# A change to a kernel

A Trainium2 kernel in Tile. Each change is traced through the code before it is run; then its result is given, and at the end why.

## The inputs

From the reference program:

~~~python
D_MODEL = 1024
BATCH = 1
SEQ = 512
DEPTH = 2
DEC_BATCH = 8
DEC_SEQ = 1
PAST_LEN = 1024
PAGE_SIZE = 128
D_FF = 2816
CONV_CH = D_MODEL // 2
CONV_A_WIDTH = 31
LRU_CH = D_MODEL // 2
LRU_BLOCKS = 8
LRU_BLOCK = LRU_CH // LRU_BLOCKS
CONV_B_WIDTH = 4
LRU_C = 8.0
ATT_HEADS = 8
ATT_HD = 64
ATT_VD = 2 * ATT_HD
N_MEM = 256
XATT_HEADS = 4
XATT_HD = D_MODEL // XATT_HEADS
Q_BLOCK = 128
N_EVEN = (DEPTH + 1) // 2
N_ODD = DEPTH // 2
EPS = 1e-6
NEG_INF = -1e30
kernel_name = 'hybrid_conformer_rglru_diffattn_step'
~~~

The reference program's inputs, by name, type and shape:

~~~text
x_prompt: float32 [1, 512, 1024]
x_sample: float32 [8, 1, 1024]
state_conv_a: float32 [1, 8, 30, 512]
state_conv_b: float32 [1, 8, 3, 512]
state_lru: float32 [1, 8, 512]
cache_k: float32 [1, 80, 128, 8, 128]
cache_v: float32 [1, 80, 128, 8, 128]
cache_mem_k: float32 [2, 8, 256, 4, 256]
cache_mem_v: float32 [2, 8, 256, 4, 256]
page_table: int32 [8, 8]
mem_prompt: float32 [1, 256, 1024]
ffn1_g: float32 [2, 1024]
ffn1_w_in: float32 [2, 1024, 5632]
ffn1_w_out: float32 [2, 2816, 1024]
mix_g: float32 [2, 1024]
even_w_in: float32 [1, 1024, 2048]
conv_a_w: float32 [1, 31, 512]
conv_a_b: float32 [1, 512]
conv_a_ln_g: float32 [1, 512]
conv_a_ln_b: float32 [1, 512]
conv_b_w: float32 [1, 4, 512]
conv_b_b: float32 [1, 512]
lru_w_a: float32 [1, 8, 64, 64]
lru_b_a: float32 [1, 512]
lru_w_x: float32 [1, 8, 64, 64]
lru_b_x: float32 [1, 512]
lru_lambda: float32 [1, 512]
even_w_out: float32 [1, 1024, 1024]
attn_w_in: float32 [1, 1024, 3072]
lam_q1: float32 [1, 64]
lam_k1: float32 [1, 64]
lam_q2: float32 [1, 64]
lam_k2: float32 [1, 64]
attn_subln_g: float32 [1, 128]
attn_w_out: float32 [1, 1024, 1024]
xattn_g: float32 [2, 1024]
xattn_w_q: float32 [2, 1024, 1024]
xattn_w_kv: float32 [2, 1024, 2048]
xattn_w_out: float32 [2, 1024, 1024]
ffn2_g: float32 [2, 1024]
ffn2_w_in: float32 [2, 1024, 5632]
ffn2_w_out: float32 [2, 2816, 1024]
final_g: float32 [1024]
~~~

## The kernel

This version passes the check below. Parts that the changes do not touch are left out, as marked.

~~~python
import math
from contextlib import ExitStack
import concourse.bass as bass
import concourse.tile as tile
from concourse import mybir
from concourse.masks import make_identity
F32 = mybir.dt.float32
R32 = mybir.dt.float32r
BF16 = mybir.dt.bfloat16
I32 = mybir.dt.int32
AF = mybir.ActivationFunctionType
OP = mybir.AluOpType
AX = mybir.AxisListType
P = 128
D = 1024
KT = 8
T = 512
NS = 8
TT = T + NS
FF = 2816
FT = FF // P
# ... lines 22 to 24 left out
WB = 2
# ... lines 26 to 41 left out
def f32(ap):
    return ap.bitcast(F32)
def halves(ap, n):
    return ap.rearrange("p (s n) -> p s n", s=2, n=n)
class Weights:
    def __init__(self, nc, raw_pool, split_pool, plan, ahead_raw=4, ahead_split=2):
        self.nc, self.raw_pool, self.split_pool, self.plan = nc, raw_pool, split_pool, plan
        self.ahead_raw, self.ahead_split = ahead_raw, ahead_split
        self.raw, self.parts = {}, {}
        self.n_raw = self.n_split = self.at = 0
    def _load(self, i):
        src, nk = self.plan[i][1:3]
        t = self.raw_pool.tile([P, KT, P], F32, name="wraw", tag="wraw")
        self.nc.sync.dma_start(t[:, :nk, :], src)
        self.raw[i] = t
    def _split(self, i):
        nk, whole = self.plan[i][2:]
        raw = self.raw.pop(i)
        if whole:
            self.parts[i] = raw
            return
        hi = self.split_pool.tile([P, KT, P], R32, name="whi", tag="whi")
        lo = self.split_pool.tile([P, KT, P], R32, name="wlo", tag="wlo")
        self.nc.scalar.copy(hi[:, :nk], raw[:, :nk])
        self.nc.vector.tensor_sub(lo[:, :nk], raw[:, :nk], f32(hi[:, :nk]))
        self.parts[i] = (hi, lo)
    def load(self):
        while self.n_raw < min(len(self.plan), self.at + 1 + self.ahead_raw):
            self._load(self.n_raw)
            self.n_raw += 1
    def prime(self, ahead=None):
        self.load()
        while self.n_split < min(len(self.plan), self.at + 1 + (self.ahead_split if ahead is None else ahead)):
            self._split(self.n_split)
            self.n_split += 1
    def next(self, key):
        assert self.plan[self.at][0] == key, (self.plan[self.at][0], key)
        self.prime()
        hl = self.parts.pop(self.at)
        self.at += 1
        return hl
class Background:
    def __init__(self):
        self.gens, self.rate, self.budget, self.busy = [], 0.0, 0.0, False
    def add(self, gen):
        self.gens.append(gen)
    def step(self):
        self.busy = True
        c = None
        while self.gens and c is None:
            try:
                c = next(self.gens[0])
            except StopIteration:
                self.gens.pop(0)
        self.busy = False
        return c
    def tick(self, us):
        if self.busy:
            return
        if not self.gens:
            self.budget = 0.0
            return
        self.budget += us * self.rate
        while self.budget > 0:
            c = self.step()
            if c is None:
                self.budget = 0.0
                return
            self.budget -= c
    def drain(self):
        while self.step() is not None:
            pass
class Filler:
    def __init__(self):
        self.gens, self.credit = [], 0.0
    def add(self, gen):
        self.gens.append(gen)
    def one(self):
        while self.gens:
            try:
                return next(self.gens[0])
            except StopIteration:
                self.gens.pop(0)
        return None
    def fill(self, us):
        self.credit += us
        while self.credit > 0:
            c = self.one()
            if c is None:
# ... lines 131 to 133 left out
    def until(self, cond):
        while not cond():
            assert self.one() is not None
    def all(self):
        while self.one() is not None:
            pass
def build(tc, a, outs):
    nc = tc.nc
    (o_yp, o_ys, o_pca, o_pcb, o_plru, o_pk, o_pv, o_pmk, o_pmv,
     o_sca, o_scb, o_slru, o_sk, o_sv) = outs
    ctx = ExitStack()
    V, S, G, PE = nc.vector, nc.scalar, nc.gpsimd, nc.tensor
    bg = Background()
    cst = ctx.enter_context(tc.tile_pool(name="cst", bufs=1))
    res = ctx.enter_context(tc.tile_pool(name="res", bufs=1))
    acts = ctx.enter_context(tc.tile_pool(name="acts", bufs=AB))
    wrawp = ctx.enter_context(tc.tile_pool(name="wrawp", bufs=4))
    wspl = ctx.enter_context(tc.tile_pool(name="wspl", bufs=WB))
    psp = ctx.enter_context(tc.tile_pool(name="psp", bufs=4, space=bass.MemoryType.PSUM))
    drp = ctx.enter_context(tc.tile_pool(name="drp", bufs=1, space=bass.MemoryType.DRAM))
    tmp = ctx.enter_context(tc.tile_pool(name="tmp", bufs=TB))
    def ps():
        return psp.tile([P, 2, 512], F32, name="ps", tag="ps")
    def t2(name="t2"):
        return tmp.tile([P, TT], F32, name=name, tag="t2")
    plan = []
    def wsrc(w, r0, nk, c0):
        return w[r0:r0 + nk * P, c0:c0 + P].rearrange("(k p) c -> p k c", p=P)
    def unit(key, w, r0, nk, c0, whole=False):
# ... lines 163 to 180 stand in the diff
    for i in range(8, 16):
        unit(("z", i), a["even_w_in"][0], 0, KT, i * P)
    plan_sq("kv0", a["xattn_w_kv"][0], 16, whole=True)
    plan_sq("mo0", a["even_w_out"][0], 2)
    plan_sq("kv1", a["xattn_w_kv"][1], KV1_EARLY, whole=True)
# ... lines 186 to 193 stand in the diff
    for h in range(KT):
        unit(("ak", h), a["attn_w_in"][0], 0, KT, D + h * P)
        unit(("av", h), a["attn_w_in"][0], 0, KT, 2 * D + h * P)
        for o in kv1_of.get(h, ()):
            unit(("kv1", o), a["xattn_w_kv"][1], 0, KT, o * P, True)
    plan_sq("mo1", a["attn_w_out"][0])
    plan_sq("xq1", a["xattn_w_q"][1])
    plan_sq("xo1", a["xattn_w_out"][1])
    plan_ffn("f2_1", a["ffn2_w_in"][1], a["ffn2_w_out"][1], CHUNKS_LAST)
    ws = Weights(nc, wrawp, wspl, plan)
# ... lines 204 to 209 left out
    xT = [res.tile([P, TT], F32, name=f"x{k}") for k in range(KT)]
# ... lines 211 to 214 left out
    def gcol(which, l, k):
        base = {"ffn1": 0, "mix": 16, "xattn": 32, "ffn2": 48, "final": 64}[which]
        c = base + l * 8 + k
        return gains[:, c:c + 1]
    caB = prmB[:, 0:4]
    lnG = prmB[:, 4:8]
    lnB = prmB[:, 8:12]
    cbB = prmB[:, 12:16]
    lbA = prmB[:, 16:20]
    lbX = prmB[:, 20:24]
    lamT = prmB[:, 24:28]
# ... lines 226 to 239 stand in the diff
                if len(self.act) == k:
                    self.act.append((acts.tile([P, TT], R32, name="ah", tag="ah"),
                                     acts.tile([P, TT], R32, name="al", tag="al")))
                ah, al = self.act[k]
                g = gcol(self.which, self.l, k)
                S.activation(ah[:, c0:c1], x, AF.Copy, scale=g)
                V.scalar_tensor_tensor(al[:, c0:c1], x, g, f32(ah[:, c0:c1]), op0=OP.mult, op1=OP.subtract)
        def square(self, k, c0=0, c1=TT):
            x = xT[k][:, c0:c1]
            if k == 0:
                S.activation(self.ss[:, c0:c1], x, AF.Square)
            else:
                sq = t2("sq")
                S.activation(sq[:, c0:c1], x, AF.Square)
                V.tensor_add(self.ss[:, c0:c1], self.ss[:, c0:c1], sq[:, c0:c1])
        def rstd(self, c0=0, c1=TT):
            if (c0, c1) not in self.done and (0, TT) not in self.done:
                todo = [r for r in ((0, T), (T, TT)) if r not in self.done and c0 <= r[0] and r[1] <= c1]
                if len(todo) == 2:
                    todo = [(0, TT)]
                for r in todo:
                    self._finish(*r)
                    self.done.add(r)
                self.done.add((c0, c1))
            return self._rstd[:, c0:c1]
        def _finish(self, c0, c1):
            n = (c1 - c0) // 2
            p = ps()
            for s in range(2):
                PE.matmul(p[:, s, :n], ones, self.ss[:, c0 + s * n:c0 + (s + 1) * n], start=True, stop=True)
            sd = t2("sd")
            S.activation(halves(sd[:, c0:c1], n), p[:, :, :n], AF.Sqrt, bias=eps_t, scale=1.0 / D)
            V.reciprocal(self._rstd[:, c0:c1], sd[:, c0:c1])
    H2 = TT // 2
    def mmq(p, hl, act, j, n, first, last):
        hi, lo = hl
        ah, al = act
        for m, (w, x) in enumerate(((hi, ah), (hi, al), (lo, ah))):
            for s in range(2):
                PE.matmul(p[:, s, :n], w[:, j, :], x[:, s * n:(s + 1) * n],
                          start=first and m == 0, stop=last and m == 2)
        us = 6 * n / 2340.0
        bg.tick(us)
        return us
    def mm3(p, hl, act, n, ks=None):
        ks = list(range(len(act)) if ks is None else ks)
        for j, k in enumerate(ks):
            mmq(p, hl, act[k], k, n, j == 0, j == len(ks) - 1)
    def mm3_gen(p, hl, act, n):
        for k in range(len(act)):
            yield mmq(p, hl, act[k], k, n, k == 0, k == len(act) - 1)
    def new_pair():
        return (acts.tile([P, TT], R32, name="ah", tag="ah"), acts.tile([P, TT], R32, name="al", tag="al"))
    def split(src, c0=0, c1=TT):
        hi, lo = new_pair()
        S.copy(hi[:, c0:c1], src[:, c0:c1])
        V.tensor_sub(lo[:, c0:c1], src[:, c0:c1], f32(hi[:, c0:c1]))
        return hi, lo
    split_act = []
    def split_psum(p, n):
        hi, lo = new_pair()
        split_act.append(S.copy(halves(hi[:, :2 * n], n), p[:, :, :n]))
        V.tensor_sub(halves(lo[:, :2 * n], n), p[:, :, :n], halves(f32(hi[:, :2 * n]), n))
        return hi, lo
    def scaled(p, rstd, name, out=None):
        n = rstd.shape[-1] // 2
# ... lines 306 to 311 stand in the diff
            cols = T if lag and ci < LAG else TT
            n = cols // 2
            if lag and ci == LAG:
                lag()
            hs = []
            for f in range(f0, f0 + nf):
                pg = ps()
                mm3(pg, ws.next((tag, "g", f)), act, n)
                pu = ps()
                mm3(pu, ws.next((tag, "u", f)), act, n)
                g = scaled(pg, nrm.rstd(0, cols), "g")
                S.activation(g[:, :cols], g[:, :cols], AF.Silu)
                u = scaled(pu, nrm.rstd(0, cols), "u")
                V.tensor_mul(u[:, :cols], g[:, :cols], u[:, :cols])
                hs.append(split(u, 0, cols))
            last = ci == len(chunks) - 1
            for o in range(KT):
                p = ps()
                mm3(p, ws.next((tag, "o", f0, o)), hs, n)
                x = halves(xT[o][:, :cols], n)
                V.scalar_tensor_tensor(x, p[:, :, :n], 0.5, x, op0=OP.mult, op1=OP.add)
                if last:
                    post(o)
    def to_rows(srcs, dst):
        for c, s in enumerate(srcs):
            n = s.shape[-1]
            PE.transpose(dst[:n, c // 4, (c % 4) * P:(c % 4 + 1) * P], s, ident)
    def row_scale(nrm, out, mult):
        r = nrm.rstd(0, TT) if (0, TT) in nrm.done else nrm.rstd(0, T)
# ... lines 341 to 343 left out
        V.tensor_scalar(out, p[:, 0, :].rearrange("p (t c) -> p t c", t=4)[:, :, 0], mult, None, op0=OP.mult)
# ... lines 345 to 347 left out
    def mem_kv(l, memT, pool, units):
        pend = None
        def finish(o, kv, p):
# ... lines 351 to 353 left out
            S.copy(kvt, p[:, 1, :256].rearrange("p (t c) -> p t c", t=2))
            c = (o % 8) * P
            if o < 8:
                nc.sync.dma_start(scrK[l][o * P:(o + 1) * P, :], kv)
                dst = o_pmk[l, 0].rearrange("t h d -> t (h d)")
            else:
                nc.sync.dma_start(scrV[l].rearrange("(t p) d -> p t d", p=P)[:, :, c:c + P], kvt)
                dst = o_pmv[l, 0].rearrange("t h d -> t (h d)")
            nc.sync.dma_start(dst.rearrange("(t p) d -> p t d", p=P)[:, :, c:c + P], kvt)
        for o in units:
            p = ps()
            w = ws.next((f"kv{l}", o))
            for k in range(KT):
                PE.matmul(p[:, 0, :256], w[:, k, :], memT[:, k, :], start=k == 0, stop=k == KT - 1)
                bg.tick(0.43)
                if k == 2 and pend:
                    finish(*pend)
                    pend = None
                yield 0.43
            kv = pool.tile([P, 256], F32, name="kv", tag="kv", bufs=1)
            S.copy(kv, p[:, 0, :256])
# ... lines 375 to 381 stand in the diff
            S.dma_start(rg[16 * n:16 * n + r], src.rearrange("(r c) -> r c", c=P))
        xin = []
        for tb in range(4):
            xi = sp.tile([P, D], F32, name=f"xin{tb}")
            nc.sync.dma_start(xi, a["x_prompt"][0, tb * P:(tb + 1) * P, :])
            xin.append(xi)
        xis = sp.tile([NS, D], F32, name="xis")
        S.dma_start(xis, a["x_sample"][:, 0, :])
        ws.load()
        pg = ps()
        PE.transpose(pg[:, 0, :72], rg, ident[:72, :72])
        for k in range(KT):
            PE.transpose(pg[:, 1, k * NS:(k + 1) * NS], xis[:, k * P:(k + 1) * P], ident[:NS, :NS])
        V.tensor_copy(gains, pg[:, 0, :72])
        for k in range(KT):
            S.copy(xT[k][:, T:], pg[:, 1, k * NS:(k + 1) * NS])
        n0 = Norm("ffn1", 0)
        px = [ps() for _ in range(4)]
        for tb in range(4):
            for k in range(KT):
                PE.transpose(px[k // 2][:, k % 2, tb * P:(tb + 1) * P], xin[tb][:, k * P:(k + 1) * P], ident)
        ws.prime(0)
        for k in range(KT):
            e = (V.tensor_copy if k // 2 % 2 == 0 else S.copy)(xT[k][:, :T], px[k // 2][:, k % 2, :])
            n0.parts(k)
        with tc.issue_after(e.ins):
# ... lines 408 to 423 stand in the diff
            pg = ps()
            PE.transpose(pg[:, 0, :45], rb, ident[:45, :45])
            PE.transpose(pg[:, 0, 64:188], rc, ident[:124, :124])
            PE.transpose(pg[:, 0, 192:224], rh, ident[:32, :32])
            V.tensor_copy(prmB, pg[:, 0, :45])
            V.tensor_copy(cw.rearrange("p t i -> p (t i)"), pg[:, 0, 64:188])
            V.tensor_copy(h0T.rearrange("p b i -> p (b i)"), pg[:, 0, 192:224])
            yield 0.1
# ... lines 432 to 438 stand in the diff
        def big(tag):
            return acts.tile([P, TT], F32, name="big" + tag, tag=tag)
        with tc.tile_pool(name="mix0", bufs=1) as mp:
            us = mp.tile([P, 4, NS, W_A], F32, name="us")
            rs = mp.tile([P, 4, NS, 4], F32, name="rs")
            ue = mp.tile([P, 4, 30 + T], F32, name="ue")
            re = mp.tile([P, 4, 3 + T], F32, name="re")
# ... lines 446 to 452 left out
            for nm in ("lru_w_a", "lru_w_x"):
# ... lines 454 to 458 left out
                gh = mp.tile([P, 4, P], R32, name=nm + "h")
                gl = mp.tile([P, 4, P], R32, name=nm + "l")
                S.copy(gh, gw)
                V.tensor_sub(gl, gw, f32(gh))
                gws.append((gh, gl))
# ... lines 464 to 467 left out
            def prep():
                for i in range(4):
                    p = ps()
                    for q in range(2):
                        PE.transpose(p[:, 0, q * 120:(q + 1) * 120], hist[:, q, i * P:(i + 1) * P], ident[:120, :120])
                    V.tensor_copy(us[:, i, :, 0:30], p[:, 0, :240].rearrange("p (b t) -> p b t", t=30))
                    yield 0.4
                p = ps()
                for i in range(4):
                    PE.transpose(p[:, 0, i * 24:(i + 1) * 24], histb[:, i * P:(i + 1) * P], ident[:24, :24])
                V.tensor_copy(rs[:, :, :, 0:3], p[:, 0, :96].rearrange("p (i b t) -> p i b t", i=4, t=3))
                yield 0.4
                for kk in range(0, KT, 2):
                    p = ps()
                    for j in range(2):
                        for tb in range(2):
                            PE.transpose(p[:, j, tb * P:(tb + 1) * P], mem[:, tb, (kk + j) * P:(kk + j + 1) * P], ident)
                    S.copy(memT[:, kk:kk + 2, :], p[:, :, :256])
                    yield 0.7
            memT = mp.tile([P, KT, 256], F32, name="memT")
            acc, mix = [big("ah") for _ in range(4)], [None] * 8
            prod = mp.tile([P, NS, W_A], F32, name="prod")
            def conv(ii):
                for i in ii:
                    S.activation(acc[i][:, :T], ue[:, i, 0:T], AF.Identity, scale=cw[:, 0, i:i + 1],
                                 bias=caB[:, i:i + 1])
                for t in range(1, W_A):
                    for i in ii:
                        V.scalar_tensor_tensor(acc[i][:, :T], ue[:, i, t:t + T], cw[:, t, i:i + 1], acc[i][:, :T],
                                               op0=OP.mult, op1=OP.add)
                        yield 0.6
                for i in ii:
                    V.tensor_mul(prod, us[:, i], cw[:, None, :, i].to_broadcast([P, NS, W_A]))
                    V.reduce_sum(acc[i][:, T:], prod, axis=AX.X)
                    V.tensor_scalar(acc[i][:, T:], acc[i][:, T:], caB[:, i:i + 1], None, op0=OP.add)
                    yield 0.9
            bg.rate = 0.4
            bg.add(prep())
            for i in range(4):
                pv = ps()
                mm3(pv, ws.next(("z", i)), act, H2)
                val = scaled(pv, nrm.rstd(), "val")
                pgt = ps()
                mm3(pgt, ws.next(("z", 4 + i)), act, H2)
                gt = scaled(pgt, nrm.rstd(), "gt")
# ... lines 513 to 515 left out
                if i == 1:
                    bg.add(conv((0, 1)))
            bg.rate = R_M
            for i in range(4):
                p = ps()
                mm3(p, ws.next(("z", 8 + i)), act, H2)
                t = scaled(p, nrm.rstd(), "br")
                S.copy(re[:, i, 3:], t[:, :T])
                S.copy(rs[:, i, :, 3], t[:, T:])
            ch = mp.tile([P, 4], F32, name="ch")
            cc = mp.tile([P, 4], F32, name="cc")
            def decay():
                sm = mp.tile([P, 5, 4], F32, name="sm")
                e_, z_, z2_, ac, rl = (sm[:, j, :] for j in range(5))
                V.tensor_scalar(rl, lamT, -1.0, 0.0, op0=OP.mult, op1=OP.max)
                V.scalar_tensor_tensor(e_, lamT, -1.0, lamT, op0=OP.mult, op1=OP.min)
                S.activation(e_, e_, AF.Exp)
                V.tensor_scalar(z_, e_, 2.0, None, op0=OP.add)
# ... lines 534 to 537 left out
                for m in (15, 13, 11, 9, 7, 5, 3, 1):
                    V.tensor_mul(ac, ac, z2_)
                    V.tensor_scalar(ac, ac, 1.0 / m, None, op0=OP.add)
                    yield 0.3
                V.tensor_mul(ac, ac, z_)
                V.scalar_tensor_tensor(rl, ac, 2.0, rl, op0=OP.mult, op1=OP.add)
                V.tensor_scalar(ch, rl, 4.0, None, op0=OP.mult)
                V.tensor_scalar(cc, rl, -8.0, None, op0=OP.mult)
                yield 0.3
            ge = [big("ah") for _ in range(4)]
            hl = mp.tile([P, 4, 1 + NS], F32, name="hl")
            def lru():
                yield from decay()
                xr = [big("al") for _ in range(4)]
                gr = [big("ah") for _ in range(4)]
                gi = [big("al") for _ in range(4)]
                for i in range(4):
                    S.activation(xr[i][:, :T], re[:, i, 0:T], AF.Identity, scale=cbW[:, i:i + 1], bias=cbB[:, i:i + 1])
                    V.tensor_scalar(xr[i][:, T:], rs[:, i, :, 0], cbW[:, i:i + 1], cbB[:, i:i + 1],
                                    op0=OP.mult, op1=OP.add)
                for i0 in (0, 2):
# ... lines 559 to 566 left out
                    for i in (i0, i0 + 1):
                        xh, xl = split(xr[i])
# ... lines 569 to 600 left out
            def norm_a():
                def channel_mean(src):
                    s1 = t2("cm")
# ... lines 604 to 644 left out
            bg.drain()
# ... lines 646 to 653 left out
            bg.drain()
# ... lines 655 to 696 left out
    class Pages:
        def __init__(self, pool, bufs):
            self.slots, self.k, self.loads, self.t = [(pool, bufs)] * bufs, 0, [], {}
            self.n = self.at = 0
# ... lines 701 to 704 left out
        def add(self, loads):
# ... lines 706 to 708 left out
        def next(self):
            while self.n < min(len(self.loads), self.at + len(self.slots)):
                pool, bufs = self.slots[self.k]
                self.k = (self.k + 1) % len(self.slots)
                t = pool.tile([P, D], F32, name="page", tag="pg", bufs=bufs)
                self.loads[self.n](t)
                self.t[self.n] = t
                self.n += 1
            t = self.t.pop(self.at)
            self.at += 1
            return t
# ... lines 720 to 729 left out
        for o, (_, nk) in enumerate(units):
# ... lines 731 to 794 left out
    def xattn_sample(l, qs, pool, dst, pages):
        qd = rows_to_dram(qs, pool, f"qxd{l}")
        yield 1.0
        sc = pool.tile([P, 2, 32], F32, name="xsc", tag="xsc", bufs=1)
# ... lines 799 to 849 left out
    class XHead:
        def __init__(self, l, pool, h, q, rs16):
            self.l, self.pool, self.h, self.q, self.rs16 = l, pool, h, q, rs16
            kr = pool.tile([P, 2, 256], F32, name="kvr", tag="kvr", bufs=2)
            nc.sync.dma_start(kr, scrK[l].rearrange("(f p) t -> p f t", p=P)[:, 2 * h:2 * h + 2, :])
            self.kp = pool.tile([P, 2, 2, 256], R32, name="kvs", tag="kvs", bufs=4)
            S.copy(self.kp[:, 0], kr)
            V.tensor_sub(self.kp[:, 1], kr, f32(self.kp[:, 0]))
            vr = pool.tile([P, 2, 256], F32, name="kvr", tag="kvr", bufs=2)
            nc.sync.dma_start(vr, scrV[l].rearrange("(t p) d -> p t d", p=P)[:, :, h * 256:(h + 1) * 256])
            self.vp = pool.tile([P, 2, 2, 256], R32, name="kvs", tag="kvs", bufs=4)
            S.copy(self.vp[:, 0], vr)
            V.tensor_sub(self.vp[:, 1], vr, f32(self.vp[:, 0]))
        def scores(self):
            p = ps()
            for qb in range(4):
                dst = p[:, qb // 2, (qb % 2) * 256:(qb % 2 + 1) * 256]
# ... lines 867 to 877 left out
            for qb in range(4):
                S.activation(pr[:, qb, :], pv[:, qb, :], AF.Exp, bias=st[:, 1, qb:qb + 1],
                             scale=self.rs16[:, qb:qb + 1], accum_out=st[:, 2, qb:qb + 1])
            V.reciprocal(st[:, 3], st[:, 2])
            for qb in range(4):
                V.tensor_scalar(pr[:, qb, :], pr[:, qb, :], st[:, 3, qb:qb + 1], None, op0=OP.mult)
            bg.tick(2.6)
        def weights(self):
# ... lines 886 to 889 left out
            self.wh = self.pool.tile([P, 2, T], R32, name="wTh", tag="wTh", bufs=1)
            self.wl = self.pool.tile([P, 2, T], R32, name="wTl", tag="wTl", bufs=1)
            S.copy(self.wh, pt)
            V.tensor_sub(self.wl, pt, f32(self.wh))
            bg.tick(0.9)
        def values(self):
# ... lines 896 to 904 left out
            for dt in range(2):
                hi, lo = new_pair()
                S.copy(hi[:, :T], po[:, dt, :])
                V.tensor_sub(lo[:, :T], po[:, dt, :], f32(hi[:, :T]))
                out.append((hi, lo))
            bg.tick(2.6)
            return out
    class OutProj:
        def __init__(self, tag, O, post):
            self.tag, self.O, self.post, self.early = tag, O, post, []
        def start(self):
            self.early = [(ps(), ws.next((self.tag, o))) for o in range(2)]
            for k in range(KT):
                for o in range(2):
                    while len(self.O) <= k:
# ... lines 920 to 922 left out
        def finish(self):
            for o in range(KT):
                if o < 2:
                    p = self.early[o][0]
                else:
                    p = ps()
                    mm3(p, ws.next((self.tag, o)), self.O, 256)
                x = halves(xT[o][:, :T], 256)
                V.tensor_add(x, p[:, :, :256], x)
                self.post(o, 0, T)
    def xattn(l, nrm, nnext, pool, cols, on_q, extra, first):
        act, n = nrm.act, cols // 2
# ... lines 935 to 937 left out
        def proj(h):
            pair = []
            for f in (2 * h, 2 * h + 1):
                p = ps()
                yield from mm3_gen(p, ws.next((f"xq{l}", f)), act, n)
                if f == 0:
                    nrm.rstd(0, cols)
                pair.append(split_psum(p, n))
                on_q(f, p)
            q[h] = pair
        for h in range(4):
            if h < first:
                for _ in proj(h):
                    pass
            else:
                fl.add(proj(h))
        O = []
        op = OutProj(f"xo{l}", O, nnext.tile_)
        extra(fl)
        fl.add(op.start())
        fl.fill(2.7)
        row_scale(nrm, rs16, 1.0 / 16)
        heads = []
        for h in range(5):
            if h < 4:
                fl.until(lambda: h in q)
                heads.append(XHead(l, pool, h, q.pop(h), rs16))
# ... lines 965 to 973 left out
    def xattn0(nrm, nnext):
        with tc.tile_pool(name="xa0", bufs=2) as pool:
            qs = pool.tile([P, KT, NS], F32, name="qs", tag="qs", bufs=1)
            os_ = pad32(pool, "pad")
            def on_q(f, p):
                V.tensor_mul(qs[:, f, :], p[:, 1, H2 - NS:H2], nrm.rstd()[:, T:])
            pages = Pages(pool, PGB0)
            wo = sq_units(a["xattn_w_out"][0])
            pages.add(mem_loads(0) + unit_loads(wo))
            def chain():
                yield from xattn_sample(0, qs, pool, os_, pages)
                p = yield from small_linear(os_, wo, pool, pages)
                for k in range(KT):
                    V.tensor_add(xT[k][:, T:], xT[k][:, T:], p[:, k, :])
                    nnext.tile_(k, T, TT)
                yield 1.0
            def extra(fl):
                def g():
                    bg.add(chain())
                    yield 0.0
                fl.add(g())
            bg.rate = R_X0
            xattn(0, nrm, nnext, pool, TT, on_q, extra, XF0)
            bg.drain()
# ... lines 998 to 1005 stand in the diff
    comb = cst.tile([64, 32], F32, name="comb")
    V.tensor_add(comb, ident[:64, 0:32], ident[:64, 32:64])
    ind = cst.tile([P, 2], F32, name="ind")
    V.memset(ind, 0.0)
    for m in range(2):
        V.memset(ind[64 * m:64 * m + 64, m:m + 1], 1.0)
    idx = cst.tile([P, 64], I32, name="idx")
    lamc = cst.tile([P, 4], F32, name="lamc")
    gsub = cst.tile([P, 1], F32, name="gsub")
    V.tensor_scalar(gsub, sublnG, 1.0 - LAM_INIT, None, op0=OP.mult)
    with tc.tile_pool(name="l1c", bufs=1) as lp:
        jp = lp.tile([P, P], F32, name="jp")
        G.iota(jp, pattern=[[1, P]], base=0, channel_multiplier=-1, allow_small_or_imprecise_dtypes=True)
        V.tensor_scalar(maskb, jp, 0.0, NEG, op0=OP.is_gt, op1=OP.mult)
# ... lines 1020 to 1022 left out
        G.dma_start(pti, a["page_table"].rearrange("b j -> (b j)")[None, :].to_broadcast([P, 64]))
        ptf = lp.tile([P, 64], F32, name="ptf")
        V.tensor_copy(ptf, pti)
        V.tensor_scalar(idx, ptf, 128.0, pr_, op0=OP.mult, op1=OP.add)
        lq = lp.tile([P, 4, 64], F32, name="lq")
        for j, nm in enumerate(("lam_q1", "lam_k1", "lam_q2", "lam_k2")):
            G.dma_start(lq[:, j, :], a[nm].to_broadcast([P, 64]))
        for j in range(2):
            V.tensor_mul(lq[:, 2 * j, :], lq[:, 2 * j, :], lq[:, 2 * j + 1, :])
            V.reduce_sum(lamc[:, j:j + 1], lq[:, 2 * j, :], axis=AX.X)
        S.activation(lamc[:, 0:2], lamc[:, 0:2], AF.Exp)
        V.tensor_sub(lamc[:, 2:3], lamc[:, 1:2], lamc[:, 0:1])
        V.tensor_scalar(lamc[:, 2:3], lamc[:, 2:3], -LAM_INIT, None, op0=OP.add)
        V.memset(lamc[0:32, 3:4], 1.0)
# ... lines 1037 to 1044 stand in the diff
        kc = a["cache_k"][0].rearrange("n p h d -> (n p) (h d)")
        vc = a["cache_v"][0].rearrange("n p h d -> (n p) (h d)")
        def pload(src, b, j):
            def f(t):
                G.indirect_dma_start(out=t, out_offset=None, in_=src,
                                     in_offset=bass.IndirectOffsetOnAxis(ap=idx[:, b * 8 + j:b * 8 + j + 1], axis=0))
            return f
        att = pool.tile([P, KT, NS], F32, name="atts", tag="atts", bufs=1)
        pn = pool.tile([P, KT, NS], F32, name="pn", tag="pn", bufs=1)
        order = []
        for g in range(2):
            bj = [(b, j) for b in range(4 * g, 4 * g + 4) for j in range(8)]
            order.append(bj)
        seq = [("k", 0)] * 32 + [("k", 1)] * K1
        nk, nv = 32 - K1, 32
        while nk or nv:
            if nk:
                seq.append(("k", 1))
                nk -= 1
            for _ in range(V_PER_K):
                if nv:
                    seq.append(("v", 0))
                    nv -= 1
        seq += [("v", 1)] * 32
        its = {(c, g): iter(order[g]) for c in "kv" for g in range(2)}
        pages.add([pload(kc if x[0] == "k" else vc, *next(its[x])) for x in seq])
        page_order()
        w_all = [None, None]
        def k_steps(g):
            sc = pool.tile([P, 8, 64], F32, name="sc", tag="sc", bufs=2)
            def reduce(b, j, pr):
                V.reduce_sum(sc[:, j, :].rearrange("p (m h b) -> p h m b", m=2, h=8)[:, :, :, b % 4],
                             pr.rearrange("p (h m d) -> p h m d", h=8, m=2), axis=AX.X)
            for b, j in order[g]:
                if j == 0:
                    bq = pool.tile([P, D], F32, name="bq", tag="bq")
                    G.dma_start(bq, qd[b:b + 1, :].to_broadcast([P, D]))
                kt = pages.next()
# ... lines 1083 to 1087 left out
            w_all[g] = sc
        def softmax(g):
            sc = w_all[g]
            p = ps()
            for j in range(8):
                PE.transpose(p[:64, j // 4, (j % 4) * P:(j % 4 + 1) * P], sc[:, j, :], ident)
# ... lines 1094 to 1105 left out
            V.tensor_scalar(nm_, mx, -0.125, None, op0=OP.mult)
            yield 1.6 * C_T
            pm = pool.tile([64, 2, 512], F32, name="pm", tag="pr", bufs=PRB)
            S.activation(pm, p[:64], AF.Exp, bias=nm_, scale=0.125, accum_out=l_)
            S.activation(pnew, snew, AF.Exp, bias=nm_, scale=0.125)
# ... lines 1111 to 1114 left out
            V.tensor_scalar(pm, pm, r_, None, op0=OP.mult)
# ... lines 1116 to 1120 left out
            PE.matmul(p[:, 1, 0:32], pnew.to_broadcast([64, P]), comb, start=True, stop=True)
# ... lines 1122 to 1124 left out
            S.copy(w[:, :8], pv[:, :, :32])
            S.copy(w[:, 8], p[:, 1, 0:32])
# ... lines 1127 to 1129 left out
        def v_steps(g):
# ... lines 1131 to 1134 left out
            for b, j in order[g]:
                jj = b % 4
                vt = pages.next()
                for h in range(8):
                    c = 32 * (h % 4)
                    PE.matmul(p[c:c + 1, h // 4, jj * P:(jj + 1) * P],
                              w[:, j, h * 4 + jj:h * 4 + jj + 1], vt[:, h * P:(h + 1) * P],
                              start=(j == 0 and jj == 0), stop=(j == 7), skip_group_check=True,
# ... lines 1143 to 1149 left out
        held = 0.0
        for x in seq:
            if x == ("v", 0) and count[x] == 0:
                while not ready():
                    yield 0.5
                yield from softmax(0)
                yield next(steps[x])
            if x == ("v", 1) and count[x] == 0:
                yield from softmax(1)
                yield next(steps[x])
            c = next(steps[x])
# ... lines 1161 to 1182 left out
    def layer1(nrm, nx, nf, sp):
# ... lines 1184 to 1209 left out
        for f0, nf_ in CHUNKS_LAST[:LAG]:
# ... lines 1211 to 1229 left out
        with tc.tile_pool(name="at1", bufs=2) as pool:
# ... lines 1231 to 1294 left out
            O = []
# ... lines 1296 to 1299 left out
            wt, state = {}, {}
            def blks(t, qb):
                return t[:, qb:3 * min(qb, 2) + qb + 1:3, :]
            def A(h, qb):
# ... lines 1304 to 1328 left out
            def B(h, qb):
                if qb == 0:
                    for part in "hl":
                        wt[part] = pool.tile([P, 10, P], R32, name="wt" + part, tag="wt" + part, bufs=1)
# ... lines 1333 to 1344 left out
            def C(h):
# ... lines 1346 to 1355 left out
            def E(h):
# ... lines 1357 to 1361 left out
                hi, lo = new_pair()
# ... lines 1363 to 1390 left out
        with tc.tile_pool(name="xa1", bufs=2) as pool, tc.tile_pool(name="pgx", bufs=2) as px:
# ... lines 1392 to 1395 left out
        def lag():
            bg.drain()
# ... lines 1398 to 1423 left out
    nf = Norm("ffn2", 1)
    nl = Norm("final", 0, hilo=False)
    with ExitStack() as ctx2:
        sp = ctx2.enter_context(tc.tile_pool(name="smp", bufs=2))
        lag, pages = layer1(nmix, nx, nf, sp)
        pages.more(ctx2.enter_context(tc.tile_pool(name="late", bufs=2)), PGL)
        bg.rate = R_F
        calls = []
        xg = []
        def post(o):
            if not calls:
                bg.drain()
                calls.append(1)
            xg.append(acts.tile([P, TT], F32, name="xg", tag="ah"))
            if o < KT - 1:
                nl.tile_(o)
                e = S.activation(xg[o], xT[o], AF.Copy, scale=gcol("final", 0, o))
                if o == 1:
                    with tc.issue_after(e.ins):
                        S.preload_act_table_set("sqrt_and_others")
            else:
                V.tensor_scalar(xg[o], xT[o], gcol("final", 0, o), None, op0=OP.mult)
        ffn("f2_1", nf, post, CHUNKS_LAST, lag)
    with tc.tile_pool(name="fin", bufs=2) as pool:
# ... lines 1448 to 1453 left out
        def sums(src, first):
# ... lines 1455 to 1493 left out
def kernel(**inputs):
# ... lines 1495 to 1503 left out
    outs = [nc.dram_tensor(f"out_{i}_dram", shape, mybir.dt.from_np(_np.dtype(dtype)), kind="ExternalOutput").ap()
# ... lines 1505 to 1509 left out
    return tuple(g.reshape(s).astype(d, copy=False) for g, (s, d) in zip(got, _OUTS))
~~~

## The check

Each version is built for the chip and then run in the instruction-level simulator with its race detector on. The run must end, and the outputs must be finite and agree with the reference within bounds. A version can fail by a data race, a semaphore race, a deadlock, NaN or inf, wrong values, a read of memory that it has not written, or a refusal by the build. The simulator fills memory that was never written with NaN and refuses most reads of bytes that still belong to an earlier tile. Tile gives a tile its slot at its first write; tiles of one tag take their slots in the order in which the code first writes them, while other ready work may be reordered; a deadlock over slots is found when the kernel is built. The race detector takes semaphore waits and drains, with what follows from them, as order. Queue order serves between TensorE's matmuls and transposes, except in the row-tile case below; on another engine it does not order a compute instruction's write after an earlier compute instruction's read, whatever the distance. It also counts as data races, when nothing orders them, two engines on one PSUM bank and 32-partition quadrant, reads included; two matmuls from different row tiles of one tiling mode into one bank and quadrant; and two Pool instructions in which different Q7 cores both read or both write the same 16 partitions, the cores being counted from each operand's start partition. A wait on an engine's compute instruction covers its earlier compute instructions. Most reads of SBUF or PSUM bytes last written under another tensor's name are refused, padding included.

## Change 1, to the kernel above

~~~diff
--- before.py
+++ after.py
@@ -163,18 +163,20 @@
         plan.append((key, wsrc(w, r0, nk, c0), nk, whole))
     CHUNKS = [(0, 8), (8, 8), (16, 6)]
     CHUNKS_LAST = [(16, 6), (0, 8), (8, 8)]
+    PLAIN = {"f1_0": (0, 1, 8, 16), "f2_0": (0, 1, 8, 16), "f1_1": (0, 8, 16)}
     LAG = 2
-    def plan_ffn(tag, win, wout, chunks=CHUNKS):
+    def plan_ffn(tag, win, wout, chunks=CHUNKS, plain=None):
         for f0, nf in chunks:
             for f in range(f0, f0 + nf):
-                unit((tag, "g", f), win, 0, KT, f * P)
-                unit((tag, "u", f), win, 0, KT, FF + f * P)
+                whole = plain is not None and f not in plain
+                unit((tag, "g", f), win, 0, KT, f * P, whole)
+                unit((tag, "u", f), win, 0, KT, FF + f * P, whole)
             for o in range(KT):
                 unit((tag, "o", f0, o), wout, f0 * P, nf, o * P)
     def plan_sq(tag, w, n=KT, o0=0, whole=False):
         for o in range(o0, n):
             unit((tag, o), w, 0, KT, o * P, whole)
-    plan_ffn("f1_0", a["ffn1_w_in"][0], a["ffn1_w_out"][0])
+    plan_ffn("f1_0", a["ffn1_w_in"][0], a["ffn1_w_out"][0], plain=PLAIN["f1_0"])
     for i in range(4):
         unit(("z", i), a["even_w_in"][0], 0, KT, i * P)
         unit(("z", 4 + i), a["even_w_in"][0], 0, KT, (4 + i) * P)
@@ -186,8 +188,8 @@
     plan_sq("mo0", a["even_w_out"][0], KT, 2)
     plan_sq("xq0", a["xattn_w_q"][0])
     plan_sq("xo0", a["xattn_w_out"][0])
-    plan_ffn("f2_0", a["ffn2_w_in"][0], a["ffn2_w_out"][0])
-    plan_ffn("f1_1", a["ffn1_w_in"][1], a["ffn1_w_out"][1])
+    plan_ffn("f2_0", a["ffn2_w_in"][0], a["ffn2_w_out"][0], plain=PLAIN["f2_0"])
+    plan_ffn("f1_1", a["ffn1_w_in"][1], a["ffn1_w_out"][1], plain=PLAIN["f1_1"])
     plan_sq("aq", a["attn_w_in"][0])
     kv1_of = {h: range(KV1_EARLY + (16 - KV1_EARLY) * (h - 1) // 7, KV1_EARLY + (16 - KV1_EARLY) * h // 7)
               for h in range(1, KT)}
@@ -226,14 +228,16 @@
     cbW = prmB[:, 28:44]
     sublnG = prmB[:, 44:45]
     class Norm:
-        def __init__(self, which, l, hilo=True):
-            self.which, self.l, self.hilo = which, l, hilo
+        def __init__(self, which, l, hilo=True, seven=None):
+            self.which, self.l, self.hilo, self.seven = which, l, hilo, seven
             self.act, self.done = [], set()
             self.ss = res.tile([P, TT], F32, name="ssum", tag="ssum", bufs=1)
             self._rstd = res.tile([P, TT], F32, name="rstd", tag="rstd", bufs=1)
         def tile_(self, k, c0=0, c1=TT):
             self.parts(k, c0, c1)
             self.square(k, c0, c1)
+            if self.seven and k % 2:
+                self.seven.operands(self, k // 2)
         def parts(self, k, c0=0, c1=TT):
             x = xT[k][:, c0:c1]
             if self.hilo:
@@ -306,6 +310,154 @@
         t = t2(name) if out is None else out
         V.tensor_mul(halves(t[:, :2 * n], n), p[:, :, :n], halves(rstd, n))
         return t
+    class Seven:
+        def __init__(self, pool):
+            self.pool = pool
+            self.T = {}
+        def operands(self, nrm, j):
+            e, o = xT[2 * j], xT[2 * j + 1]
+            ge, go = (gcol(nrm.which, nrm.l, k) for k in (2 * j, 2 * j + 1))
+            sc = self.pool.tile([P, 5, H2], F32, name="tsc", tag="tsc")
+            xo = t2("xo")
+            S.activation(sc[:, 0::4, :], e.rearrange("p (s n) -> p s n", s=2), AF.Copy, scale=ge)
+            S.activation(xo, o, AF.Copy, scale=go)
+            b22 = xo[:, H2:]
+            V.tensor_sub(sc[:, 0, :], sc[:, 4, :], sc[:, 0, :])
+            V.tensor_sub(sc[:, 1:3, :], sc[:, 0::4, :], b22[:, None, :].to_broadcast([P, 2, H2]))
+            V.tensor_add(sc[:, 3, :], xo[:, :H2], sc[:, 1, :])
+            hi = self.pool.tile([P, 4, H2], R32, name="th", tag=f"th{j}")
+            lo = self.pool.tile([P, 4, H2], R32, name="tl", tag=f"tl{j}")
+            S.copy(hi, sc[:, :4])
+            V.tensor_sub(lo, sc[:, :4], f32(hi))
+            self.T[j] = (hi, lo)
+        def prep(self, tag, f, out):
+            g = ws.next((tag, "g", f))
+            u = ws.next((tag, "u", f))
+            a11, a12 = g[:, 0::2, :], g[:, 1::2, :]
+            a21, a22 = u[:, 0::2, :], u[:, 1::2, :]
+            def pair(tag, pool, shape, bufs=None):
+                kw = {} if bufs is None else {"bufs": bufs}
+                return tuple(pool.tile(shape, R32, name=tag[0] + x, tag=tag[1] + x, **kw) for x in ("hi", "lo"))
+            s12 = self.pool.tile([P, 2, 4, P], F32, name="sums", tag="sums", bufs=2)
+            V.tensor_add(s12[:, 0], a21, a22)
+            yield
+            V.tensor_sub(s12[:, 1], a11, s12[:, 0])
+            gh, gl = (wspl.tile([P, KT, P], R32, name=x, tag=x) for x in ("whi", "wlo"))
+            S.copy(gh[:, :4], g[:, :4])
+            yield
+            S.copy(gh[:, 4:], g[:, 4:])
+            V.tensor_sub(gl, g, f32(gh))
+            yield
+            h12, l12 = pair("ss", self.pool, [P, 2, 4, P], 3)
+            S.copy(h12[:, 0], s12[:, 0])
+            S.copy(h12[:, 1], s12[:, 1])
+            V.tensor_sub(l12, s12, f32(h12))
+            yield
+            s43 = self.pool.tile([P, 2, 4, P], F32, name="sums", tag="sums", bufs=2)
+            V.tensor_add(s43[:, 0], a12, s12[:, 1])
+            yield
+            V.tensor_sub(s43[:, 1], a21, a11)
+            h43, l43 = pair("ss", self.pool, [P, 2, 4, P], 3)
+            S.copy(h43[:, 0], s43[:, 0])
+            yield
+            S.copy(h43[:, 1], s43[:, 1])
+            V.tensor_sub(l43, s43, f32(h43))
+            yield
+            h22, l22 = pair("ww", self.pool, [P, 4, P], 2)
+            S.copy(h22, a22)
+            V.tensor_sub(l22, a22, f32(h22))
+            out.update(a11=(gh[:, 0::2, :], gl[:, 0::2, :]), a12=(gh[:, 1::2, :], gl[:, 1::2, :]), a22=(h22, l22),
+                       s1=(h12[:, 0], l12[:, 0]), s2=(h12[:, 1], l12[:, 1]),
+                       s4=(h43[:, 0], l43[:, 0]), s3=(h43[:, 1], l43[:, 1]))
+        def product(self, dst, w, ops, first):
+            for j in range(4):
+                xh, xl = ops(j)
+                for m, (wt, x) in enumerate(((w[0], xh), (w[0], xl), (w[1], xh))):
+                    PE.matmul(dst[:, :H2], wt[:, j, :], x, start=first and j == 0 and m == 0,
+                              stop=j == 3 and m == 2, skip_group_check=True)
+            bg.tick(12 * H2 / 2340.0)
+        def run(self, nrm, w, step, before):
+            def b(k, s):
+                return lambda j: tuple(x[:, s * H2:(s + 1) * H2] for x in nrm.act[2 * j + k])
+            def t(i):
+                return lambda j: tuple(x[:, i, :] for x in self.T[j])
+            pa = ps()
+            A, B = pa[:, 0], pa[:, 1]
+            g, u = t2("g"), t2("u")
+            r = nrm.rstd()
+            self.product(A, w["a11"], b(0, 0), True)
+            step()
+            before()
+            S.copy(g[:, :H2], A[:, :H2])
+            self.product(B, w["s1"], t(0), True)
+            step()
+            S.copy(u[:, H2:], B[:, :H2])
+            self.product(A, w["s2"], t(1), False)
+            step()
+            S.copy(g[:, H2:], A[:, :H2])
+            self.product(B, w["s4"], b(1, 1), False)
+            step()
+            self.product(A, w["s3"], t(2), False)
+            S.copy(u[:, :H2], A[:, :H2])
+            V.tensor_add(g[:, H2:], g[:, H2:], B[:, :H2])
+            step()
+            pc = ps()
+            C = pc[:, 0]
+            self.product(C, w["a12"], b(1, 0), True)
+            V.tensor_add(u[:, H2:], u[:, :H2], u[:, H2:])
+            step()
+            self.product(A, w["a22"], t(3), False)
+            V.tensor_add(g[:, :H2], g[:, :H2], C[:, :H2])
+            V.tensor_mul(g, g, r)
+            S.activation(g, g, AF.Silu)
+            step()
+            def rest():
+                V.tensor_mul(u[:, :H2], g[:, :H2], A[:, :H2])
+                V.tensor_mul(u[:, H2:], g[:, H2:], u[:, H2:])
+                return split(u)
+            return rest
+    def ffn7(tag, nrm, post, seven, chunks=CHUNKS):
+        plain = PLAIN[tag]
+        for ci, (f0, nf) in enumerate(chunks):
+            hs, after = [], []
+            def rest():
+                while after:
+                    hs.append(after.pop(0)())
+            w = None
+            for f in range(f0, f0 + nf):
+                nxt, todo = {}, iter(())
+                def step():
+                    next(todo, None)
+                if f in plain:
+                    pg = ps()
+                    mm3(pg, ws.next((tag, "g", f)), nrm.act, H2)
+                    wu = ws.next((tag, "u", f))
+                    if f + 1 < f0 + nf and f + 1 not in plain:
+                        todo = seven.prep(tag, f + 1, nxt)
+                    pu = ps()
+                    for _ in mm3_gen(pu, wu, nrm.act, H2):
+                        step()
+                    g = scaled(pg, nrm.rstd(), "g")
+                    S.activation(g, g, AF.Silu)
+                    u = t2("u")
+                    V.tensor_mul(halves(u, H2), halves(g, H2), pu[:, :, :H2])
+                    hs.append(split(u))
+                else:
+                    if f + 1 < f0 + nf:
+                        todo = seven.prep(tag, f + 1, nxt)
+                    after.append(seven.run(nrm, w, step, rest))
+                for _ in todo:
+                    pass
+                w = nxt
+            rest()
+            r = nrm.rstd()
+            for o in range(KT):
+                p = ps()
+                mm3(p, ws.next((tag, "o", f0, o)), hs, H2)
+                t = scaled(p, r, "t")
+                V.scalar_tensor_tensor(xT[o], t, 0.5, xT[o], op0=OP.mult, op1=OP.add)
+                if ci == len(chunks) - 1:
+                    post(o)
     def ffn(tag, nrm, post, chunks=CHUNKS, lag=None):
         act = nrm.act
         for ci, (f0, nf) in enumerate(chunks):
@@ -375,7 +527,13 @@
             pend = (o, kv, p)
         if pend:
             finish(*pend)
-    with tc.tile_pool(name="start", bufs=1) as sp:
+    with ExitStack() as ctx1:
+        sp = ctx1.enter_context(tc.tile_pool(name="start", bufs=1))
+        rb = sp.tile([45, P], F32, name="rb")
+        rc = sp.tile([124, P], F32, name="rc")
+        rh = sp.tile([32, P], F32, name="rh")
+        ctx2 = ExitStack()
+        sp = ctx2.enter_context(tc.tile_pool(name="xin", bufs=1))
         rg = sp.tile([72, P], F32, name="rg")
         for n, (nm, r) in enumerate((("ffn1_g", 16), ("mix_g", 16), ("xattn_g", 16), ("ffn2_g", 16), ("final_g", 8))):
             src = a[nm] if nm == "final_g" else a[nm].rearrange("l d -> (l d)")
@@ -408,16 +566,14 @@
             ws.prime(1)
         for k in range(KT):
             n0.square(k)
-        rb = sp.tile([45, P], F32, name="rb")
+        ctx2.close()
         r = 0
         for nm in ("conv_a_b", "conv_a_ln_g", "conv_a_ln_b", "conv_b_b", "lru_b_a", "lru_b_x", "lru_lambda"):
             G.dma_start(rb[r:r + 4], a[nm][0].rearrange("(r c) -> r c", c=P))
             r += 4
         G.dma_start(rb[28:44], a["conv_b_w"][0].rearrange("t (r c) -> (t r) c", c=P))
         G.dma_start(rb[44:45], a["attn_subln_g"])
-        rc = sp.tile([124, P], F32, name="rc")
         G.dma_start(rc, a["conv_a_w"][0].rearrange("t (r c) -> (t r) c", c=P))
-        rh = sp.tile([32, P], F32, name="rh")
         G.dma_start(rh, a["state_lru"][0].rearrange("b (r c) -> (b r) c", c=P))
         def start_params():
             yield 10.0
@@ -432,7 +588,10 @@
         bg.rate = 0.3
         bg.add(start_params())
         nmix = Norm("mix", 0)
-        ffn("f1_0", n0, nmix.tile_)
+        seven = Seven(ctx1.enter_context(tc.tile_pool(name="seven", bufs=1)))
+        for j in range(KT // 2):
+            seven.operands(n0, j)
+        ffn7("f1_0", n0, nmix.tile_, seven)
         bg.drain()
     def even_mixer(nrm, post):
         act = nrm.act
@@ -998,8 +1157,6 @@
     nf = Norm("ffn2", 0)
     xattn0(nx, nf)
     bg.rate = 0.3
-    n1 = Norm("ffn1", 1)
-    ffn("f2_0", nf, n1.tile_)
     idb = cst.tile([P, P], BF16, name="idb")
     V.tensor_copy(idb, ident)
     maskb = cst.tile([P, P], BF16, name="maskb")
@@ -1037,8 +1194,14 @@
         V.tensor_copy(lamc[32:64, 3:4], lamc[32:64, 2:3])
     neglam = lamc[:, 2:3]
     rowco = lamc[:64, 3:4]
-    nmix = Norm("mix", 1)
-    ffn("f1_1", n1, nmix.tile_)
+    with tc.tile_pool(name="seven", bufs=1) as pool:
+        seven = Seven(pool)
+        for j in range(KT // 2):
+            seven.operands(nf, j)
+        n1 = Norm("ffn1", 1, seven=seven)
+        ffn7("f2_0", nf, n1.tile_, seven)
+        nmix = Norm("mix", 1)
+        ffn7("f1_1", n1, nmix.tile_, seven)
     def self_attn_sample(qs, ks, vs, pool, dst, ready, pages, page_order):
         qd = rows_to_dram(qs, pool, "qad")
         yield 1.0
~~~

### Trace

**1. The hunks, in order.**
- Plan: `PLAIN` and `plain=` mark the g/u units of non-plain f as `whole`. The "o" units keep `whole=False`.
- Norm: `seven` argument; `tile_` calls `seven.operands` after each odd k.
- New `Seven`: tags `tsc`, `th0..3`, `tl0..3`, `sums` (2), `shi`/`slo` (3), `whi`/`wlo` (2). It also takes `whi`/`wlo` tiles from `wspl`, and PSUM tag `ps`.
- New `ffn7`, which runs `prep` of f+1 under the matmuls of f.
- Start block: two nested pools; `rb`, `rc`, `rh` move to the outer one; `ctx2.close()` precedes their DMAs.
- f1_0, f2_0 and f1_1 use `ffn7`. The f2_0 call moves below the layer-1 constants.

**2. Is the seven-product algebra right?** In `operands`, `sc[:, 0::4, :]` holds B11 in slot 0 and B12 in slot 4. Slot 0 then becomes T1 = B12-B11. Slots 1 and 2 become T1-B22 = -T2 and B12-B22 = -T3. Slot 3 is B21-T2 = -T4. On the weight side, `s12[:, 1]` = a11-S1 = -S2, `s43[:, 0]` = a12-S2 = S4, and `s43[:, 1]` = a21-a11 = -S3.
In `run`, A = P1, then A += (-S2)(-T2) gives U2, then (-S3)(-T3) gives U3, then A22(-T4) gives C21. B = P5, then += P3. g's right half is U2+P5+P3 = C12. u's right half is U3+P5 = C22. g's left half is P1 + `C` = C11. Every sign agrees, so the values are right if the code runs.

**3. PSUM.** `pa[:, 0]` and `pa[:, 1]` are 512 fp32 each, that is one 2 KiB bank each. A and B therefore sit in different banks, and the start of B does not clear the bits of A. `S.copy(g[:, H2:], A[:, :H2])` reads a partial sum that the next product into A extends. The Trainium skill's PSUM page allows a synchronised read in the middle of a group, with adds continuing where the bits are set. The waits come from tile tracking of `pa`. Each later product into A has `first=False`, so j == 0 does not restart the group. PSUM tiles are two banks each with 4 slots. Per f, `pa` and `pc` are taken and `rest` reads A one f later, so `pa` of f, `pc` of f, `pa` of f+1 are live. That fits in four.

**4. Plan against use.** For f1_0 chunk (0, 8): f=0 and 1 are plain, 2..7 whole. Every chunk starts with a plain f (0, 8, 16), so `w` is never None in `run`. For f=0, f+1=1 is plain and no prep starts. For f=1, `wu` is taken before `prep(2)` asks for g2, so the key order g1, u1, g2, u2 holds. `hs` order: f=0 and f=1 append directly, then each `rest` appends one f; the final `rest()` adds f=7. Eight entries in order.

**5. Slots of `whi`.** `WB = 2` gives `wspl` two slots per tag. Who writes `whi` now? Both `Weights._split`, for non-whole units, and `prep`, by `gh, gl = (wspl.tile(...) ...)`. The unit indices of chunk 0 are g_f = 2f, u_f = 2f+1, o0 = 16, o1 = 17.

First trips: `next` for g0 (at=0) primes while `n_split < at + 3`, so g0, u0 and g1 are split. u0 adds u1. g1 (at=2) reaches index 4, g2, which is whole and takes no slot. So the order of `whi` is g0, u0, g1, u1, gh2. gh2 needs g1's slot; the matmuls of g1 depend on nothing of f=2. This closes without trouble.

Middle trip, f=4 running with prep(5): `next` for g5 (at=10) reaches 12 = g6, whole; u5 reaches 13, whole. `whi` order is gh4, gh5. gh5 takes the slot of gh3, freed once f=3's products end. Fine.

**6. Last trip, prep(7) while f=6 runs.** `g = ws.next((tag, "g", 7))` has at=14. `prime` splits up to index 16: g7 and u7 are whole, and 16 is o0, for which `whole` is False. So `self.nc.scalar.copy(hi[:, :nk], raw[:, :nk])` first writes a `whi` tile for o0. `u = ws.next((tag, "u", 7))` has at=15 and splits index 17, o1, another `whi` tile. Only afterwards does prep reach `S.copy(gh[:, :4], g[:, :4])`.

First-write order is thus gh5, gh6, o0, o1, gh7. o0 takes the slot of gh5 and o1 that of gh6. gh7 then needs the slot of o0.

**7. Can o0 be released before gh7?** The readers of o0 are `mm3(p, ws.next((tag, "o", f0, o)), hs, H2)`, which loops over all eight entries of `hs`. Entry 7 is `split(u)` from the `rest` of f=7. That u needs `self.product(A, w["a11"], b(0, 0), True)`, with `w["a11"]` a view of gh7. The cycle is: gh7's first write waits for o0's release, o0's release waits for the matmul on hs[7], and hs[7] waits for gh7. `wlo` repeats it with gl7.

**8. Does anything printed open the cycle?** Could the order of first writes move? Tiles of one tag are first written in code order, so gh7 cannot pass o0 and o1. Could the look-ahead be smaller? `ws = Weights(nc, wrawp, wspl, plan)` keeps `ahead_split=2`, and `next` calls `prime()` with no argument. The earlier `ws.prime(0)` and `ws.prime(1)` affect only indices 0 and 1. In the old `ffn`, o0 and o1 could hold slots ahead of use because g7 and u7 had been split before them; here g7's split comes after. Lines 204 to 209 are left out, and only a changed look-ahead there would alter this.

**9. Remaining places.** `wraw` has four slots; at prep(7) these are g7, u7, o0 and o1, and the next load waits for g7, which is itself stuck behind gh7 through `V.tensor_sub(gl, g, f32(gh))`. The `shi`/`slo` tags use two tiles per f from three slots; the third waits on f-1's products, already emitted. `rb`, `rc` and `rh` are written by DMA before `start_params` reads them. The full SBUF total cannot be formed from the printed lines; the `seven` pool adds about 78 KiB, while `xin` is closed first.

**10. Weighing.** The algebra, banks and plan keys hold. The slot cycle of steps 6 and 7 occurs in chunk 0 of the first FFN and holds on every schedule, since it rests on tile order and data dependence. A space refusal stays possible but unshown. The forecast is a deadlock over `whi` slots, found when the kernel is built.

Verdict before the run: it deadlocks (chance of passing: 5 in 100).

### Result

The version deadlocked.

~~~text
DeadlockException: Deadlock detected!
Tile whi_1168 (needed by I-1170, InstTensorCopy from kernel.py::346) is waiting for a slot of tag 'whi' (without tag= or offset=, a tile's tag is its name) of pool 'wspl' (bufs=2); all of that tag's slots are held by whi_1136, whi_1142.
Tile wraw_1427 (needed by I-1428, InstDMACopy from kernel.py::55) is waiting for a slot of tag 'wraw' (without tag= or offset=, a tile's tag is its name) of pool 'wrawp' (bufs=4); all of that tag's slots are held by wraw_1134, wraw_1140, wraw_1369, wraw_870.
If the tiles on a line above must be live at the same time, raise bufs= for their tag or give some of them another tag.
  line 1669, in kernel: with tile.TileContext(nc) as tc:
~~~

## Trying a fix

Steps 6 and 7 found this fault: the waiting `whi_1168` is gh7, and `whi_1136` and `whi_1142` are the splits of o0 and o1. `prep` must write gh and gl before later units are split; zero look-ahead there needs no further slot.

~~~diff
--- before.py
+++ after.py
@@ -75,7 +75,7 @@
             self._split(self.n_split)
             self.n_split += 1
-    def next(self, key):
+    def next(self, key, ahead=None):
         assert self.plan[self.at][0] == key, (self.plan[self.at][0], key)
-        self.prime()
+        self.prime(ahead)
         hl = self.parts.pop(self.at)
         self.at += 1
@@ -332,6 +332,6 @@
             self.T[j] = (hi, lo)
         def prep(self, tag, f, out):
-            g = ws.next((tag, "g", f))
-            u = ws.next((tag, "u", f))
+            g = ws.next((tag, "g", f), 0)
+            u = ws.next((tag, "u", f), 0)
             a11, a12 = g[:, 0::2, :], g[:, 1::2, :]
             a21, a22 = u[:, 0::2, :], u[:, 1::2, :]
~~~

At each chunk end the order becomes gh6, gh7, o0, o1, so o0 waits only for products of f=6 and o1 for those of f=7, none of which reads an output weight. The raw look-ahead stays, so the `wraw` wait ends once `prep` finishes reading g7. No bytes are added. The left-out values of `AB` and `TB`, and a space or race fault hidden behind the deadlock, remain the risk; passing is more likely than not. Chance of passing: 77 in 100.

The patched version passed the check.

The pass confirms the order repair and shows no second fault in values, races or space; the patched version was not run on a chip. It cures the fault. "`prep` must write gh and gl before later units are split" is too strong: a separate tag with its own slots would also break the cycle, for more space. The early splits of the output units during `prep` are given up, while the raw loads keep their look-ahead. The order "gh6, gh7, o0, o1" names chunk 0 alone: in the other two chunks the last two `prep` tiles are gh14 and gh15, and gh20 and gh21, ahead of that chunk's first two output units.

## Why change 1 failed

What decides the case is the checker's rule, as stated with the task, that tiles of one tag are first written in code order; the cycle itself follows from the code. Before the change only `_split` filled these tags, in plan order, which is also the order of use, so a tile's slot never came free only through work that needed a later tile.

On a chip. The build stops while the instructions are being ordered, so no program exists and nothing reaches a chip.

The trace in hindsight. Steps 6 and 7 decided it. Step 9 errs once, in "the next load waits for g7": the message has `wraw_1427` blocked while later loads than g7's, such as `wraw_1369`, already hold slots. Units 18, 19 and 20 likely got in, on the slots of o0, o1 and u7, and unit 21 is the one that waits for g7. "the third waits on f-1's products" is incomplete: the fourth tile, f+1's `h43`, waits on the running f's s1 and s2 products. Step 8 left the unseen lines after `Weights` open; the result shows no look-ahead change there that breaks the cycle. The pass of the patched version settles the doubts on values, in the simulator, and on space, when the kernel is built.

To carry over. When code takes tiles by hand from a pool that a look-ahead loader also fills, write out the first-write order wherever the two meet, here at the start and at the end of each chunk, and check that no tile is released only by work that needs a later tile which itself waits for that slot.
